# A change to a kernel

A Trainium2 kernel in Tile. Each change is traced through the code before it is run; then its result is given, and at the end why.

## The inputs

From the reference program:

~~~python
D_MODEL = 1024
BATCH = 1
SEQ = 1024
DEPTH = 1
D_MIX = D_MODEL
D_LRU = 512
LRU_BLOCKS = 8
LRU_BLOCK_W = D_LRU // LRU_BLOCKS
LRU_C = 8.0
D_GDN = D_MIX - D_LRU
GDN_HEADS = 4
GDN_HEAD_DIM = D_GDN // GDN_HEADS
CONV_W = 4
CHUNK = 64
N_GROUPS = 4
EXPERTS_PER_GROUP = 8
N_EXPERTS = N_GROUPS * EXPERTS_PER_GROUP
TOP_K = 2
D_EXPERT = 512
MOE_BLOCK = 256
D_PLE = 256
EPS = 1e-6
IN_COLS = 2 * D_LRU + 4 * D_GDN + 2 * GDN_HEADS
kernel_name = 'hymba_rglru_gdn_hmoe_layer'
~~~

The reference program's inputs, by name, type and shape:

~~~text
x: float32 [1, 1024, 1024]
p: float32 [1, 1, 1024, 256]
norm_mix: float32 [1, 1024]
w_in: float32 [1, 1024, 3080]
lru_conv_w: float32 [1, 4, 512]
lru_conv_b: float32 [1, 512]
lru_wa: float32 [1, 8, 64, 64]
lru_ba: float32 [1, 512]
lru_wi: float32 [1, 8, 64, 64]
lru_bi: float32 [1, 512]
lru_lambda: float32 [1, 512]
lru_out_norm: float32 [1, 512]
gdn_conv_w: float32 [1, 4, 1536]
gdn_a_log: float32 [1, 4]
gdn_dt_bias: float32 [1, 4]
gdn_out_norm: float32 [1, 128]
w_out: float32 [1, 1024, 1024]
norm_ffn: float32 [1, 1024]
w_router_group: float32 [1, 1024, 4]
b_router_group: float32 [1, 4]
w_router_expert: float32 [1, 1024, 32]
b_router_expert: float32 [1, 32]
w_exp_gate: float32 [1, 32, 1024, 512]
w_exp_up: float32 [1, 32, 1024, 512]
w_exp_down: float32 [1, 32, 512, 1024]
norm_ple: float32 [1, 1024]
w_ple_gate: float32 [1, 1024, 1024]
w_ple: float32 [1, 256, 1024]
norm_final: float32 [1024]
~~~

## The kernel

This version passes the check below. Parts that the changes do not touch are left out, as marked.

~~~python
from contextlib import ExitStack
import concourse.bass as bass
import concourse.tile as tile
from concourse import mybir
from concourse._compat import with_exitstack
from concourse.masks import make_identity
F32 = mybir.dt.float32
F32R = mybir.dt.float32r
I32 = mybir.dt.int32
AF = mybir.ActivationFunctionType
OP = mybir.AluOpType
AX = mybir.AxisListType
P = 128
S = 1024
D = 1024
NT = S // P
KT = D // P
COLS = 3080
DL = 512
NH = 4
NE = 32
NG = 4
EPG = 8
DE = 512
DP = 256
EPS = 1e-6
NEG = -30000.0
EXPERTS = [g * EPG + i for i in range(EPG) for g in range(NG)]
BATCHES = ((0, 2), (2, 4), (4, 6), (6, 8))
NB = 4
FILL = 3
ORDERED = {mybir.EngineType.PE, mybir.EngineType.Activation, mybir.EngineType.DVE, mybir.EngineType.Pool}
def newton_rsqrt(nc, pool, x, n, tag, bufs=2):
    r = pool.tile([P, n], F32, tag=tag + "_r", bufs=bufs)
    t = pool.tile([P, n + (n == 1)], F32, tag=tag + "_t")
# ... lines 36 to 47 left out
def log1p_unit(nc, pool, e, n, tag):
    d = pool.tile([P, n], F32, tag=tag + "_d")
    s = pool.tile([P, n], F32, tag=tag + "_s")
    q = pool.tile([P, n], F32, tag=tag + "_q")
# ... lines 52 to 60 left out
def bcast_rows(ap, n, off=0):
    return bass.AP(tensor=ap.tensor, offset=ap.offset + off, ap=[[0, P], [1, n]])
def cols(ap, n, off=0):
    return bass.AP(tensor=ap.tensor, offset=ap.offset + off, ap=[[1, P], [P, n]])
@with_exitstack
def layer(ctx, tc, x, p, norm_mix, w_in, lru_conv_w, lru_conv_b, lru_wa, lru_ba, lru_wi, lru_bi,
# ... lines 67 to 70 left out
    cst = ctx.enter_context(tc.tile_pool(name="cst", bufs=1, reuse_waits="tile"))
    ps = ctx.enter_context(tc.tile_pool(name="ps", bufs=8, space=bass.MemoryType.PSUM))
    drm = ctx.enter_context(tc.tile_pool(name="drm", bufs=1, space=bass.MemoryType.DRAM))
    sm = ctx.enter_context(tc.tile_pool(name="sm", bufs=2, reuse_waits="tile"))
    def bank():
        b = ps.tile([P, 512], F32, tag="ps")
        return b
    ident = cst.tile([P, P], F32, name="ident")
    make_identity(nc, ident)
    ones = cst.tile([P, P], F32, name="ones")
    nc.gpsimd.memset(ones, 1.0)
    tri = cst.tile([P, P], F32, name="tri")
    nc.gpsimd.affine_select(tri, ones, pattern=[[1, P]], base=0, channel_multiplier=-1,
                            compare_op=OP.is_ge, fill=0.0)
    low = cst.tile([P, P], F32, name="low")
    nc.gpsimd.affine_select(low, ones, pattern=[[-1, P]], base=0, channel_multiplier=1,
                            compare_op=OP.is_gt, fill=0.0)
    neg = cst.tile([P, P], F32, name="neg")
    nc.vector.tensor_scalar(neg, tri, -1.0, -NEG, op0=OP.add, op1=OP.mult)
    h_d = drm.tile([NT, P, D], F32, name="h_d")
    xn_d = drm.tile([S, D], F32, name="xn_d")
    zs_d = drm.tile([NT, P, DL], F32, name="zs_d")
    u_d = drm.tile([P, NT, NH, P], F32, name="u_d")
    at_d = drm.tile([NT, P, NH, P], F32, name="at_d")
    r_d = drm.tile([P, NT, NH, P], F32, name="r_d")
    q_d = drm.tile([P, NT, NH, P], F32, name="q_d")
    mid = ctx.enter_context(ExitStack())
    g_p = mid.enter_context(tc.tile_pool(name="g_p", bufs=1, reuse_waits="tile"))
    ba = g_p.tile([P, NT, 8], F32, name="ba")
    yl = g_p.tile([P, 4, S], F32, name="yl")
    lss = g_p.tile([P, NT], F32, name="lss")
    pj = ExitStack()
    xp = pj.enter_context(tc.tile_pool(name="xp", bufs=1, reuse_waits="tile"))
    xh = xp.tile([P, KT, S], F32R, name="xh")
    xl = xp.tile([P, KT, S], F32R, name="xl")
    wp = pj.enter_context(tc.tile_pool(name="wp", bufs=2, reuse_waits="tile"))
    wv = w_in[0].rearrange("(k p) c -> p k c", p=P)
    zst = ExitStack()
    zp = zst.enter_context(tc.tile_pool(name="zp", bufs=1, side="right", reuse_waits="tile"))
    xtp = zst.enter_context(tc.tile_pool(name="xt", bufs=3, side="right", reuse_waits="tile"))
    wz = zp.tile([P, KT, 520], F32, name="wz")
    wzh = zp.tile([P, KT, 520], F32R, name="wzh")
    wzl = zp.tile([P, KT, 520], F32R, name="wzl")
    gmix = zp.tile([P, D], F32, name="gmix")
    def load_x(t):
        xt = xtp.tile([P, D], F32, tag="xt")
        nc.sync.dma_start(xt, x[0, t * P:(t + 1) * P, :])
        return xt
    xts = {0: load_x(0)}
    grow = zp.tile([1, D], F32, name="grow")
# ... lines 121 to 127 left out
    VEC = ((lru_conv_w, 16), (gdn_conv_w, 48), (lru_conv_b, 4), (lru_ba, 4), (lru_bi, 4), (lru_lambda, 4),
           (lru_out_norm, 4), (gdn_out_norm, 1), (norm_ffn, 8), (norm_ple, 8))
    NV = sum(n for _, n in VEC)
    vrow = zp.tile([NV, P], F32, name="vrow")
# ... lines 132 to 135 left out
    vec = cst.tile([P, NV], F32, name="vec")
# ... lines 137 to 140 left out
    alog = cst.tile([P, NH], F32, name="alog")
    dtb = cst.tile([P, NH], F32, name="dtb")
    vecs += [(alog, bcast_rows(gdn_a_log, NH)), (dtb, bcast_rows(gdn_dt_bias, NH))]
    def softplus(src, n, tag, sign):
        e = sm.tile([P, n], F32, tag=tag + "e", bufs=1)
        m = sm.tile([P, n], F32, tag=tag + "m", bufs=1)
        nc.vector.tensor_scalar(m, src, -1.0, None, op0=OP.mult)
        nc.vector.tensor_tensor(e, src, m, op=OP.min)
        nc.scalar.activation(e, e, AF.Exp)
        l = log1p_unit(nc, sm, e, n, tag)
        nc.vector.tensor_scalar(m, src, sign, 0.0, op0=OP.mult, op1=OP.max)
        o = sm.tile([P, n], F32, tag=tag + "o", bufs=1)
        nc.vector.tensor_add(o, l, m)
        return o
    zero = zp.tile([P, 512], F32, name="zero")
    nc.gpsimd.memset(zero, 0.0)
    streams = []
    def tick(n=1):
        for _ in range(n):
            for g in list(streams):
                if next(g, 0) == 0:
                    streams.remove(g)
    def mm3(o, ah, al, bh, bl, n):
        i = 0
        for a, b in ((ah, bh), (al, bh), (ah, bl)):
            for k in range(n):
                nc.tensor.matmul(o, a(k), b(k), start=(i == 0), stop=(i == 3 * n - 1))
                i += 1
    def mm3_steps(o, ah, al, bh, bl, n):
        i = 0
        for a, b in ((ah, bh), (al, bh), (ah, bl)):
            for k in range(n):
                nc.tensor.matmul(o, a(k), b(k), start=(i == 0), stop=(i == 3 * n - 1))
                i += 1
                if i == 3 * n // 2:
                    yield 1
    def h4(b):
        return b.rearrange("p (h i) -> p h i", h=NH)
    def x_norm(t):
        xt = xts[t]
        if t + 1 < NT:
            xts[t + 1] = load_x(t + 1)
        junk = xtp.tile([P, D], F32, tag="junk", bufs=1)
        ss = sm.tile([P, 1], F32, tag="ss")
        nc.scalar.activation(junk, xt, AF.Square, accum_out=ss)
        nc.vector.tensor_scalar(ss, ss, 1.0 / D, EPS, op0=OP.mult, op1=OP.add)
        rs = newton_rsqrt(nc, sm, ss, 1, "nx")
        nc.vector.scalar_tensor_tensor(xt, xt, rs, gmix, op0=OP.mult, op1=OP.mult)
    def x_T(t):
        xt = xts[t]
        for half in range(2):
            pt = bank()
            for k in range(4):
                kk = 4 * half + k
                nc.tensor.transpose(pt[:, k * P:(k + 1) * P], xt[:, kk * P:(kk + 1) * P], ident)
            ks, tk = slice(4 * half, 4 * half + 4), slice(t * P, (t + 1) * P)
            nc.scalar.activation(xh[:, ks, tk], h4(pt), AF.Copy)
            nc.vector.tensor_sub(xl[:, ks, tk], h4(pt), xh[:, ks, tk])
    def z_mm(t):
        tk = slice(t * P, (t + 1) * P)
        res = []
        for half in range(2):
            if (t, half) == (0, 1):
                x_T(1)
            pz = bank()
            cs = slice(half * 260, half * 260 + 260)
            mm3(pz[:, :260], lambda k: xh[:, k, tk], lambda k: xl[:, k, tk], lambda k: wzh[:, k, cs],
                lambda k: wzl[:, k, cs], KT)
            res.append(pz)
        return res
    def z_post(t, pzs):
        zt = xtp.tile([P, DL], F32, tag="zt", bufs=2)
        for half, pz in enumerate(pzs):
            w = 260 - 8 * half
            th = xtp.tile([P, 260], F32, tag="th", bufs=2)
            nc.scalar.activation(th[:, :w], pz[:, :w], AF.Tanh, scale=0.5)
            nc.vector.scalar_tensor_tensor(zt[:, half * 260:half * 260 + w], th[:, :w], 1.0,
                                           pz[:, :w], op0=OP.add, op1=OP.mult)
            if half:
                nc.vector.tensor_copy(ba[:, t, :], pz[:, 252:260])
        nc.sync.dma_start(zs_d[t], zt)
    order = []
    order += [2 * DL + base + h * P for base in (512, 0) for h in range(NH)]
    for g in range(4):
        order += [g * P, DL + g * P]
    order += [2 * DL + 1024 + h * P for h in range(NH)]
    raw, ready = {}, {}
    def fetch(i):
        if i < len(order) and i not in raw:
            w = wp.tile([P, KT, P], F32, tag="w", bufs=3)
            nc.sync.dma_start(w, wv[:, :, order[i]:order[i] + P])
            raw[i] = w
    def split(i):
        if i < len(order):
            wh = wp.tile([P, KT, P], F32R, tag="wh")
            wl = wp.tile([P, KT, P], F32R, tag="wl")
            nc.scalar.activation(wh, raw[i], AF.Copy)
            nc.vector.tensor_sub(wl, raw[i], wh)
            ready[i] = wh, wl
    x_norm(0)
    for k in range(0, KT, 2):
        nc.scalar.activation(wzh[:, k:k + 2, :], wz[:, k:k + 2, :], AF.Copy)
        (nc.vector, nc.gpsimd)[k // 2 % 2].tensor_sub(wzl[:, k:k + 2, :], wz[:, k:k + 2, :], wzh[:, k:k + 2, :])
    x_T(0)
    x_norm(1)
    for t in range(NT):
        if t + 2 < NT:
            x_norm(t + 2)
        else:
            fetch(t + 2 - NT)
        pzs = z_mm(t)
        if t + 2 < NT:
            x_T(t + 2)
        else:
            split(t + 2 - NT)
        z_post(t, pzs)
        if t == 2:
            for dst, src in vecs:
                nc.sync.dma_start(dst, src)
    pvec = bank()
    nc.tensor.transpose(pvec[:, 0:NV], vrow, ident[0:NV, 0:NV])
    nc.vector.tensor_copy(vec, pvec[:, 0:NV])
    c8 = cst.tile([P, 4], F32, name="c8")
    sc8 = cst.tile([P, 4], F32, name="sc8")
    spl = softplus(lam, 4, "spl", -1.0)
    nc.vector.tensor_scalar(c8, spl, -4.0, None, op0=OP.mult)
    nc.vector.tensor_scalar(sc8, spl, 4.0, None, op0=OP.mult)
    hba = cst.tile([P, 2, 4], F32, name="hba")
    nc.vector.tensor_scalar(hba[:, 0, :], ba_, 0.5, None, op0=OP.mult)
    nc.vector.tensor_scalar(hba[:, 1, :], bi_, 0.5, None, op0=OP.mult)
    for m in (r_d, q_d):
        nc.sync.dma_start(m.rearrange("p c h i -> p c (h i)"), zero[:, None, :].to_broadcast([P, NT, NH * P]))
    zst.close()
    cv = pj.enter_context(tc.tile_pool(name="cv", bufs=2, reuse_waits="tile"))
    kvs = ExitStack()
    kqp = kvs.enter_context(tc.tile_pool(name="kqp", bufs=1, side="right", reuse_waits="tile"))
    kq = kqp.tile([P, NH, 2, S], F32, name="kq")
    def proj(i, post):
        fetch(i + 2)
        wh, wl = ready.pop(i)
        for half in range(2):
            hs = slice(half * 512, half * 512 + 512)
            pp = bank()
            mm3(pp, lambda k: wh[:, k, :], lambda k: wl[:, k, :], lambda k: xh[:, k, hs],
                lambda k: xl[:, k, hs], KT)
            post(half, pp)
            tick()
        if i + 2 < len(order):
            split(i + 2)
    def padder():
        pre = cv.tile([P, S + 3], F32, tag="pre")
        nc.gpsimd.memset(pre[:, 0:3], 0.0)
        def post(half, pp):
            nc.scalar.activation(pre[:, 3 + half * 512:515 + half * 512], pp, AF.Copy)
        return pre, post
    def conv(pre, w, g, dst, t0=0, n=S):
        for j in range(1, 4):
            nc.vector.scalar_tensor_tensor(dst, pre[:, t0 + j:t0 + j + n], w[:, j, g:g + 1], dst,
                                           op0=OP.mult, op1=OP.add)
    def qkv(m, h, g, pre, dst, t0=0, n=S):
        dst = dst[:, t0:t0 + n]
        if m == 2 and n == S:
            nc.scalar.activation(dst, pre[:, t0:t0 + n], AF.Copy, scale=cvg[:, 0, g:g + 1])
        else:
            nc.vector.tensor_scalar(dst, pre[:, t0:t0 + n], cvg[:, 0, g:g + 1], None, op0=OP.mult)
        conv(pre, cvg, g, dst, t0, n)
        if n == S:
            th = cv.tile([P, S], F32, tag="tnh", bufs=1)
        else:
            th = bank()
            if m == 2:
                yield 1
        nc.scalar.activation(th, dst, AF.Tanh, scale=0.5)
        if m == 2 or n == S:
            yield 1
        nc.vector.scalar_tensor_tensor(dst, th, 1.0, dst, op0=OP.add, op1=OP.mult)
        if m < 2:
            if t0 == 0:
                sqt[:] = [sqp.tile([P, S], F32R, tag=tag, name=tag) for tag in ("sh", "sl")]
            sh, sl = (a[:, t0:t0 + n] for a in sqt)
            nc.scalar.activation(th, dst, AF.Square)
            nc.scalar.activation(sh, th, AF.Copy)
            nc.vector.tensor_sub(sl, th, sh)
            yield 1
            for half in range(t0 // 512, (t0 + n) // 512):
                for i, sq in enumerate((sh, sl)):
                    nc.tensor.matmul(kss[half][0:2 * NH, :], row8[:, m * NH + h, :],
                                     sq[:, half * 512 - t0:half * 512 - t0 + 512],
                                     start=(added[half] == 0), stop=(added[half] == 4 * NH - 1))
                    added[half] += 1
            if t0 + n == S:
                summed.append(1)
    summed, sqt, added = [], [], [0, 0]
    sqs = ExitStack()
    sqp = sqs.enter_context(tc.tile_pool(name="sq", bufs=1, side="right", reuse_waits="tile"))
    row8f = sqp.tile([P, 2 * NH, 2 * NH], F32, name="row8f")
    nc.gpsimd.memset(row8f, 0.0)
    for j in range(2 * NH):
        nc.gpsimd.memset(row8f[:, j, j:j + 1], 1.0)
    row8 = sqp.tile([P, 2 * NH, 2 * NH], F32R, name="row8")
    nc.vector.tensor_copy(row8, row8f)
    kss = [bank(), bank()]
    for m in range(2):
        for h in range(NH):
            pre, post = padder()
            g = (512, 0)[m] // P + h
            def halves_of(half, pp, h=h, pre=pre, post=post, g=g):
                post(half, pp)
                streams.append(qkv(1, h, g, pre, kq[:, h, 1, :], half * 512, 512))
            last = (m, h) == (1, NH - 1)
            proj(4 * m + h, halves_of if last else post)
            if not last:
                streams.append(qkv(m, h, g, pre, kq[:, h, m, :]))
    N32 = NT * NH
    def small(name):
        b = g_p.tile([P, NT, NH], F32, name=name)
        return b, b.rearrange("p t h -> p (t h)")
    beta, beta_f = small("beta")
    nc.scalar.activation(beta, ba[:, :, 0:NH], AF.Tanh, scale=0.5)
    nc.vector.tensor_scalar(beta_f, beta_f, 0.5, 0.5, op0=OP.mult, op1=OP.add)
    dec, dec_f = small("dec")
    nc.vector.tensor_add(dec, ba[:, :, NH:], dtb[:, None, :].to_broadcast([P, NT, NH]))
    spa = softplus(dec_f, N32, "spa", 1.0)
    ea = cst.tile([P, NH], F32, name="ea")
    nc.scalar.activation(ea, alog, AF.Exp)
    nc.vector.tensor_scalar(ea, ea, -1.0, None, op0=OP.mult)
    nc.vector.tensor_mul(dec, spa.rearrange("p (t h) -> p t h", h=NH), ea[:, None, :].to_broadcast([P, NT, NH]))
    egc, egc_f = small("egc")
    negc, negc_f = small("negc")
    egl, egl_f = small("egl")
    elc, elc_f = small("elc")
    ks2 = g_p.tile([P, 2, NT, NH], F32, name="ks2")
    ks2_f = ks2.rearrange("p m t h -> p (m t h)")
    rq, rq_f = small("rq")
    nk, nk_f = small("nk")
    bp, bp_f = small("bp")
    by, by_f = small("by")
    def scalars():
        pg = bank()
        nc.tensor.matmul(pg[:, 0:N32], tri, dec_f, start=True, stop=True)
        nc.tensor.matmul(pg[:, N32:2 * N32], ones, dec_f, start=True, stop=True)
        nc.tensor.matmul(pg[:, 2 * N32:3 * N32], low, dec_f, start=True, stop=True)
        nc.scalar.activation(egc_f, pg[:, 0:N32], AF.Exp)
        nc.vector.tensor_scalar(negc_f, egc_f, -1.0, None, op0=OP.mult)
        nc.scalar.activation(egl_f, pg[:, N32:2 * N32], AF.Exp)
        nc.scalar.activation(elc_f, pg[:, 2 * N32:3 * N32], AF.Exp)
        pk = bank()
        for half, o in enumerate(kss):
            ksr = gd.tile([2 * NH, 512], F32, tag="ksr")
            nc.scalar.activation(ksr, o[0:2 * NH, :], AF.Copy)
            for t in range(4):
                nc.tensor.transpose(pk[:, (4 * half + t) * 8:(4 * half + t) * 8 + 8], ksr[:, t * P:(t + 1) * P],
                                    ident[0:2 * NH, 0:2 * NH])
        nc.vector.tensor_scalar(ks2, pk[:, 0:NT * 8].rearrange("p (t m h) -> p m t h", t=NT, m=2), 0.25, EPS,
                                op0=OP.mult, op1=OP.add)
        rsk = newton_rsqrt(nc, sm, ks2_f, 2 * N32, "nk")
        nc.vector.tensor_scalar(rq_f, rsk[:, N32:], 0.5 * P ** -0.5, None, op0=OP.mult)
        nc.vector.tensor_mul(nk_f, rsk[:, :N32], ks2_f[:, :N32])
        nc.vector.reciprocal(bp_f, ks2_f[:, :N32])
        nc.vector.scalar_tensor_tensor(bp_f, bp_f, 0.25, beta_f, op0=OP.mult, op1=OP.mult)
        nc.vector.tensor_mul(by_f, bp_f, elc_f)
    gst = ExitStack()
    gd = gst.enter_context(tc.tile_pool(name="gd", bufs=1, reuse_waits="tile"))
    dech = gd.tile([P, NT, NH], F32R, name="dech")
    decl = gd.tile([P, NT, NH], F32R, name="decl")
    nc.vector.tensor_copy(dech, dec)
    nc.vector.tensor_sub(decl, dec, dech)
    lowr = gd.tile([P, P], F32R, name="lowr")
    nc.vector.tensor_copy(lowr, low)
    def blocks(t, d):
        t = t[:]
        return bass.AP(tensor=t.tensor, offset=t.offset + 32 * d * S * NH + 32 * d,
                       ap=[[P, 32], [S * NH, 32], [1, 32]])
    def chunk_a(c):
        cs = slice(c * P, (c + 1) * P)
        pr = bank()
        for k, part in enumerate((dech, decl)):
            gl = gd.tile([P, NH, P], F32R, tag="gl", bufs=2)
            nc.gpsimd.tensor_mul(gl, tri[:, None, :].to_broadcast([P, NH, P]),
                                 part[:, c, :, None].to_broadcast([P, NH, P]))
            nc.tensor.matmul(h4(pr), lowr, gl, start=(k == 0), stop=(k == 1))
        dd = gd.tile([P, NH, P], F32, tag="dd")
        nc.vector.tensor_tensor(dd, h4(pr), neg[:, None, :].to_broadcast([P, NH, P]), op=OP.min)
        nc.scalar.activation(dd, dd, AF.Exp)
        pks = []
        for hp in range(2):
            pk = bank()
            for j in range(2):
                h = 2 * hp + j
                nc.tensor.matmul(pk[:, j * 256:j * 256 + 256], kq[:, h, 0, cs], kq[:, h, :, cs],
                                 start=True, stop=True)
            pks.append(pk.rearrange("p (j m i) -> p j m i", j=2, m=2))
        return dd, pks
    def chunk_b(c, dd, pks):
        at = gd.tile([P, NH, P], F32, tag="at", bufs=1)
        U = gd.tile([P, NH, P], F32, tag="U")
        for hp, p4 in enumerate(pks):
            nc.vector.tensor_mul(at[:, 2 * hp:2 * hp + 2, :], p4[:, :, 1, :], dd[:, 2 * hp:2 * hp + 2, :])
            for j in range(2):
                h = 2 * hp + j
                nc.vector.scalar_tensor_tensor(U[:, h, :], p4[:, j, 0, :], bp[:, c, h:h + 1], dd[:, h, :],
                                               op0=OP.mult, op1=OP.mult)
        nc.gpsimd.affine_select(U, U, pattern=[[0, NH], [1, P]], base=0, channel_multiplier=-1,
                                compare_op=OP.is_gt, fill=0.0)
        nc.sync.dma_start(at_d[c], at)
        nc.sync.dma_start(u_d[:, c], U)
    solved = []
    def within():
        while len(summed) < 8:
            yield 1
        scalars()
        yield 1
        prev = None
        for c in range(NT):
            cur = chunk_a(c)
            if prev:
                chunk_b(c - 1, *prev)
            prev = cur
            yield 1
        chunk_b(NT - 1, *prev)
        gst.close()
        sv = gst.enter_context(tc.tile_pool(name="sv", bufs=1, reuse_waits="tile"))
        ub = sv.tile([P, 32, 32], F32, tag="ub")
        rb = sv.tile([P, 32, 32], F32, tag="rb")
# ... lines 465 to 470 left out
        for j in range(31, 0, -1):
            n = 32 - j
            tb = sv.tile([P, 256], F32, tag="tb")
# ... lines 474 to 486 left out
    def lru(g, pre, ge):
        xc = lr.tile([P, S], F32, tag="xc")
# ... lines 489 to 493 left out
        for m in range(2):
            gt = lr.tile([P, S], F32, tag=f"gt{m}")
# ... lines 496 to 502 left out
        a = lr.tile([P, S], F32, tag="a")
# ... lines 504 to 532 left out
    for g in range(4):
        pre, post = padder()
        proj(8 + 2 * g, post)
        if g == 0:
            while len(summed) < 8:
                tick()
            sqs.close()
            lr = lrs_.enter_context(tc.tile_pool(name="lr", bufs=1, side="right", reuse_waits="tile"))
            wbd = lr.tile([P, 2, 4, P], F32, name="wbd")
            nc.gpsimd.memset(wbd, 0.0)
            ysq = lr.tile([P, S], F32, name="ysq")
# ... lines 544 to 547 left out
        ge = lr.tile([P, S], F32, tag="ge", bufs=2)
# ... lines 549 to 551 left out
    vT, held = None, []
    rws = ExitStack()
    wo = w_out[0].rearrange("(k p) c -> p k c", p=P)
    for h in range(NH):
        pre, post = padder()
        def halves_of(half, pp, h=h, pre=pre, post=post):
            post(half, pp)
            streams.append(qkv(2, h, 8 + h, pre, vT[:, h, :], half * 512, 512))
# ... lines 560 to 562 left out
        if h == 1:
# ... lines 564 to 566 left out
            vp = kvs.enter_context(tc.tile_pool(name="vp", bufs=1, side="right", reuse_waits="tile"))
            vT = vp.tile([P, NH, S], F32, name="vT")
            rwp = rws.enter_context(tc.tile_pool(name="rw", bufs=1, side="right", reuse_waits="tile"))
            rw = rwp.tile([P, 4, D], F32, name="rw")
# ... lines 571 to 584 left out
    def split_wo(pool, raw, fast):
        wh = pool.tile([P, 4, D], F32R, tag="woh")
        wl = pool.tile([P, 4, D], F32R, tag="wol")
        for k in range(4):
            nc.scalar.activation(wh[:, k], raw[k], AF.Copy)
            (nc.vector if k >= fast else nc.gpsimd).tensor_sub(wl[:, k], raw[k], wh[:, k])
        return wh, wl
    wop = mid.enter_context(tc.tile_pool(name="wo", bufs=2, reuse_waits="tile"))
    ops = ExitStack()
    op = ops.enter_context(tc.tile_pool(name="op", bufs=8, reuse_waits="tile"))
    w2s = ExitStack()
    wo2 = w2s.enter_context(tc.tile_pool(name="wo2", bufs=1, reuse_waits="tile"))
    tkv = cst.tile([P, 2, NT, 3], F32, name="tkv")
    io128 = cst.tile([P, 2 * P], F32, name="io128")
    nc.gpsimd.iota(io128, pattern=[[1, 2 * P]], base=0, channel_multiplier=0, allow_small_or_imprecise_dtypes=True)
    BIG = 1e30
    rt = wop
    io32 = rt.tile([P, NE], F32, name="io32", bufs=1)
    nc.gpsimd.iota(io32, pattern=[[1, NE]], base=0, channel_multiplier=0, allow_small_or_imprecise_dtypes=True)
    io32b = rt.tile([P, NE], F32, name="io32b", bufs=1)
    nc.vector.tensor_scalar(io32b, io32, 99.0, None, op0=OP.add)
    trs = rt.tile([P, P], F32, name="trs", bufs=1)
    nc.vector.tensor_sub(trs, tri, ident)
    base = rt.tile([P, NE], F32, name="base", bufs=1)
# ... lines 609 to 613 left out
    def lru_parts(t):
        yh = wop.tile([P, 4, P], F32R, tag="yh")
        yo = wop.tile([P, 4, P], F32R, tag="yo")
        for g in range(4):
            nc.scalar.activation(yh[:, g, :], yl[:, g, t * P:(t + 1) * P], AF.Copy, scale=lon[:, g:g + 1])
            nc.vector.scalar_tensor_tensor(yo[:, g, :], yl[:, g, t * P:(t + 1) * P], lon[:, g:g + 1],
                                           yh[:, g, :], op0=OP.mult, op1=OP.subtract)
        return yh, yo
# ... lines 622 to 624 left out
    def lru_out():
        parts = parts0
        for t in range(NT):
            yh, yo = parts
            xt = wop.tile([P, D], F32, tag="ht")
# ... lines 630 to 641 left out
    def by_tile(a):
        return a.rearrange("p (q k) -> p k q", k=KT)
    fill = lru_out()
    gffn = wop.tile([P, D], F32, name="gffn", bufs=1)
    wr = wop.tile([P, KT, 36], F32, name="wr", bufs=1)
    br = wop.tile([P, 36], F32, name="br", bufs=1)
    idx = cst.tile([P, 2, 2, NE], I32, name="idx")
    gts = cst.tile([P, 2, NE], F32, name="gts")
    cnt = cst.tile([P, NE], I32, name="cnt")
    pos = cst.tile([P, 2, NT], F32, name="pos")
    NOV = 15
    ovb = cst.tile([P, NOV], F32, name="ovb")
    ove = cst.tile([P, NOV], I32, name="ove")
    novi = cst.tile([P, 1], I32, name="novi")
    y_d = drm.tile([2 * S, D], F32, name="y_d")
# ... lines 657 to 660 left out
    ch = chs.enter_context(tc.tile_pool(name="ch", bufs=2, reuse_waits="tile"))
    m1 = ch.tile([P, P], F32, name="m1", bufs=1)
    m2 = ch.tile([P, P], F32, name="m2", bufs=1)
# ... lines 664 to 668 left out
    St0 = ch.tile([P, NH, P], F32, tag="St")
    nc.gpsimd.memset(St0, 0.0)
    def cr(t, off):
        return t.rearrange("p h (a i) -> p h a i", a=2)[:, :, :, off:off + 32]
    inv, tok, outs, chained = {}, {}, {}, []
    def combine(c):
        cs = slice(c * P, (c + 1) * P)
        kc = ch.tile([P, NH, P], F32, tag="kc")
        vc = ch.tile([P, NH, P], F32, tag="vc")
        R = ch.tile([P, NH, P], F32, tag="R")
        Q = ch.tile([P, NH, P], F32, tag="Q")
        U = ch.tile([P, NH, P], F32, tag="U")
        at = ch.tile([P, NH, P], F32, tag="at")
        nc.sync.dma_start(U, u_d[:, c])
        nc.sync.dma_start(Q, q_d[:, c])
        C1 = ch.tile([P, NH, P], F32, tag="C1", bufs=1)
# ... lines 685 to 702 left out
        V = ch.tile([P, NH, P], F32, tag="V", bufs=1)
# ... lines 704 to 716 left out
        V2 = ch.tile([P, NH, 64], F32, tag="V2", bufs=1)
# ... lines 718 to 725 left out
    def chain():
        St = St0
        for c in range(NT):
# ... lines 729 to 735 left out
            if c == 3:
                grow = wop.tile([P, D], F32, tag="xn", name="grow")
# ... lines 738 to 754 left out
            y = ch.tile([P, NH, P], F32, tag="y", bufs=1)
            y2 = ch.tile([P, NH, P], F32, tag="y2", bufs=1)
# ... lines 757 to 761 left out
            o = op.tile([P, NH, P], F32, tag="o")
            nc.vector.tensor_mul(o, h4(pq), egc[:, c, :, None].to_broadcast([P, NH, P]))
            yield 1
            if c < NT - 1:
# ... lines 766 to 768 left out
                Sn = ch.tile([P, NH, P], F32, tag="St")
# ... lines 770 to 782 left out
    def norm_gate(c, o):
        os = sm.tile([P, NH], F32, tag="os")
        zt = ch.tile([P, NH, P], F32, tag="zt", bufs=1)
        nc.sync.dma_start(zt, zs_d[c].rearrange("p (h i) -> p h i", h=NH))
        jk = ch.tile([P, P], F32, tag="jk", bufs=1)
# ... lines 788 to 800 left out
    def out_prep(c):
        o = gated[c]
        ht = wop.tile([P, D], F32, tag="ht")
        nc.sync.dma_start(ht, h_d[c])
        pt = bank()
        for h in range(NH):
            nc.tensor.transpose(pt[:, h * P:(h + 1) * P], o[:, h, :], ident)
        gh = wop.tile([P, NH, P], F32R, tag="yh")
        gl = wop.tile([P, NH, P], F32R, tag="yo")
        nc.scalar.activation(gh, h4(pt), AF.Copy, scale=gon)
        nc.vector.scalar_tensor_tensor(gl, h4(pt), gon, gh, op0=OP.mult, op1=OP.subtract)
        prepared[c] = gh, gl, ht
    def out_mm(c, n):
        gh, gl, ht = prepared[c]
        ns = slice(n * 512, n * 512 + 512)
        pp = bank()
        mm3(pp, lambda k: gh[:, k, :], lambda k: gl[:, k, :], lambda k: oh3[:, k, ns], lambda k: ol3[:, k, ns], 4)
        return pp
    def out_add(c, n, pp):
        ht = prepared[c][2]
        ns = slice(n * 512, n * 512 + 512)
        nc.vector.tensor_add(ht[:, ns], ht[:, ns], pp)
        if n == 1:
            nc.sync.dma_start(h_d[c], ht)
    xns, rss, xfs, lps = {}, {}, {}, {}
    def ffn_sq(c):
        xns[c] = wop.tile([P, D], F32, tag="xn", name="xn")
        rss[c] = sm.tile([P, 1], F32, tag="ss", name="ss")
        nc.scalar.activation(xns[c], prepared[c][2], AF.Square, accum_out=rss[c])
    def ffn_T(c, half):
        ht = prepared[c][2]
        pt = bank()
        for k in range(4):
            kk = 4 * half + k
            nc.tensor.transpose(pt[:, k * P:(k + 1) * P], ht[:, kk * P:(kk + 1) * P], ident)
        xf = wop.tile([P, 4, P], F32, tag="xf")
        nc.scalar.activation(xf, h4(pt), AF.Copy)
        xfs[c, half] = xf
    def ffn_rs(c):
        ss = rss[c]
        nc.vector.tensor_scalar(ss, ss, 1.0 / D, EPS, op0=OP.mult, op1=OP.add)
        rss[c] = newton_rsqrt(nc, sm, ss, 1, "nx")
    def ffn_logits(c, half):
        if half == 0:
            lps[c] = bank()
        for k in range(4):
            kk = 4 * half + k
            nc.tensor.matmul(lps[c][:, 0:36], xfs[c, half][:, k, :], wr[:, kk, :],
                             start=(kk == 0), stop=(kk == KT - 1))
    def ffn_lgs(c):
        nc.vector.scalar_tensor_tensor(lgs[:, c, :], lps[c][:, 0:36], rss[c], br, op0=OP.mult, op1=OP.add)
    def ffn_xn(c, eng, queue=nc.sync):
        xn, ht = xns[c], by_tile(prepared[c][2])
        xk, gk = (a.rearrange("p (k q) -> p k q", k=KT) for a in (xn, gffn))
        if eng is nc.scalar:
            eng.activation(xk, ht, AF.Copy, scale=rss[c])
            nc.gpsimd.tensor_mul(xn, xn, gffn)
        else:
            eng.scalar_tensor_tensor(xk, ht, rss[c], gk, op0=OP.mult, op1=OP.mult)
        queue.dma_start(xn_d[c * P:(c + 1) * P, :], xn)
    lgs = rt.tile([P, NT, 36], F32, name="lgs", bufs=1)
    tables = []
    routed = []
    def route(t0, t1):
        T = t1 - t0
        def tl(n, tag):
            b = (rt if t1 < NT else rt2).tile([P, NB, n], F32, tag="r" + tag, bufs=1)
            return b[:, 0:T]
        def along(x, n):
            return x.to_broadcast([P, T, n])
        def first_max(v, n, tag):
            m, c, i, o = tl(1, tag + "m"), tl(n, "c"), tl(1, tag + "i"), tl(n, tag + "o")
            nc.vector.tensor_reduce(m, v, axis=AX.X, op=OP.max)
            nc.vector.tensor_tensor(c, v, along(m, n), op=OP.is_equal)
            nc.vector.scalar_tensor_tensor(c, c, -99.0, io32b[:, None, 0:n].to_broadcast([P, T, n]),
                                           op0=OP.mult, op1=OP.add)
            nc.vector.tensor_reduce(i, c, axis=AX.X, op=OP.min)
            nc.vector.tensor_tensor(o, io32[:, None, 0:n].to_broadcast([P, T, n]), along(i, n), op=OP.is_equal)
            return m, i, o
        lgg, lge = lgs[:, t0:t1, 0:NG], lgs[:, t0:t1, NG:]
        gm, gi, go = first_max(lgg, NG, "g")
        ge, pg = tl(NG, "ge"), tl(1, "pg")
# ... lines 883 to 895 left out
        M = tl(NE, "M")
# ... lines 897 to 909 left out
        nc.vector.scalar_tensor_tensor(pg, m2, 1.0, pg, op0=OP.add, op1=OP.mult)
        nc.vector.reciprocal(tkv[:, 0, t0:t1, 2:3], pg)
        nc.vector.tensor_mul(tkv[:, 1, t0:t1, 2:3], tkv[:, 0, t0:t1, 2:3], m2)
        rk = tl(NE, "rk")
        nc.vector.tensor_add(rk, pr3[:, 0:T], base[:, None, :].to_broadcast([P, T, NE]))
# ... lines 915 to 917 left out
        for k, (o, i) in enumerate(((o1, i1), (o2, i2))):
            rr = tl(1, f"rr{k}")
            nc.vector.tensor_mul(em, o, rk)
            nc.vector.reduce_sum(rr, em, axis=AX.X)
            pool = rt2 if k and t0 >= NT - 4 else rt
            vals = pool.tile([P, NB, 3, NE], F32, tag="vals", bufs=1)
            sls = []
            for t in range(T):
                nc.vector.tensor_mul(vals[:, t], o[:, t:t + 1, :].to_broadcast([P, 3, NE]),
                                     tkv[:, k, t0 + t, :, None].to_broadcast([P, 3, NE]))
            if t1 < NT:
                yield 1
            for t in range(T):
                sl = pool.tile([P, 2 * P], F32, tag="sl", bufs=2)
                nc.vector.tensor_scalar(sl, io128, rr[:, t], None, op0=OP.is_equal)
                sls.append(sl)
            if t1 < NT:
                yield 1
            for t, sl in enumerate(sls):
                for b in range(2):
                    nc.tensor.matmul(tables[b][:, 0:3 * NE], sl[:, b * 96:b * 96 + P],
                                     vals[:, t].rearrange("p v e -> p (v e)"),
                                     start=(t0 + t == 0 and k == 0), stop=(t0 + t == NT - 1 and k == 1))
            nc.vector.scalar_tensor_tensor(pos[:, k, t0:t1, None], i, float(S), rr, op0=OP.mult, op1=OP.add)
            if t1 < NT:
                yield 1
        routed.extend(range(t0, t1))
    comb = [combine(0), combine(1)]
    next(comb[0])
# ... lines 947 to 954 left out
    def beside(g):
        i = 0
        while next(g, 0):
            yield 1
            i += 1
            if not chained and i % FILL == 0:
                yield 1
# ... lines 962 to 967 left out
    wo3 = w2bs.enter_context(tc.tile_pool(name="wo3", bufs=1, reuse_waits="tile"))
    mw = ctx.enter_context(tc.tile_pool(name="mw", bufs=6, side="right", reuse_waits="tile"))
    raw = []
    for k in (4, 6):
        w = mw.tile([P, 2048], F32, tag="w")
# ... lines 973 to 990 left out
    def ring_tile(dt=F32):
        pool, tag = ring.pop(0)
        ring.append((pool, tag))
        w = pool.tile([P, 2048], dt, tag=tag, name="w", bufs=6 if pool is mw else 1)
        return w
    def raw_half(n=1):
        for _ in range(n):
            if halves:
                src = halves.pop()
                w = ring_tile()
                nc.sync.dma_start(w.rearrange("p (k c) -> p k c", k=src.shape[1]), src)
                raws.append(w)
    def next_raw(n):
        w = raws[0:n]
        del raws[0:n]
        return w
# ... lines 1007 to 1015 left out
    def step(r, n=1):
        for _ in range(n):
            if r is not None:
                next(r, 0)
# ... lines 1020 to 1056 left out
    rt2 = mid.enter_context(tc.tile_pool(name="rt2", bufs=1, reuse_waits="tile"))
    s0 = ctx.enter_context(tc.tile_pool(name="s0", bufs=1, side="right", reuse_waits="tile"))
    MORE = 9
    ring[0:0] = [(s0, f"w{i}") for i in range(MORE)]
    xg2 = [s0.tile([P, D], F32, name=f"xg{i}") for i in range(2)]
# ... lines 1062 to 1085 left out
    def gather(xg, idx, rows=slice(0, P)):
        nc.gpsimd.indirect_dma_start(out=xg[rows], out_offset=None, in_=xn_d[:],
                                     in_offset=bass.IndirectOffsetOnAxis(ap=idx[rows], axis=0),
                                     bounds_check=S - 1, oob_is_err=False)
    def of_rows(e, f, lo=0, hi=96):
        if hi - lo == 32:
            f(slice(0, hi))
        else:
            half = lo + (hi - lo) // 64 * 32
            with tc.If(rows_[e] > half) as more:
                of_rows(e, f, half, hi)
            with more.Else():
                of_rows(e, f, lo, half)
    def index(dst, src):
        f = rt.tile([P, 2 * NE], F32, tag="ixf")
        nc.vector.tensor_scalar(f, src, 0.0, 8192.0, op0=OP.is_equal, op1=OP.mult)
        nc.vector.scalar_tensor_tensor(dst, src, -1.0, f, op0=OP.add, op1=OP.add)
    def slots_of(e, b, v):
        return idx[:, b, v, EXPERTS[e]:EXPERTS[e] + 1]
# ... lines 1105 to 1111 left out
    nb = rt.tile([P, NE], F32, name="nb", bufs=1)
# ... lines 1113 to 1115 left out
    cum = rt.tile([P, NE], F32, name="cum", bufs=1)
    onr = rt.tile([P, NE], F32, name="onr", bufs=1)
# ... lines 1118 to 1120 left out
    cmp = rt.tile([P, NOV, NE], F32, name="cmp", bufs=1)
    nc.vector.tensor_tensor(cmp, cum[:, None, :].to_broadcast([P, NOV, NE]),
                            io32[:, 0:NOV, None].to_broadcast([P, NOV, NE]), op=OP.is_le)
    oe = rt.tile([P, NOV], F32, name="oe", bufs=1)
# ... lines 1125 to 1130 left out
    nc.vector.scalar_tensor_tensor(ovb, oe, float(S), ovb, op0=OP.mult, op1=OP.add)
    mid.close()
    scat = []
    def scatter(y, idx, rows=slice(0, P)):
        i = nc.gpsimd.indirect_dma_start(out=y_d[:], out_offset=bass.IndirectOffsetOnAxis(ap=idx[rows], axis=0),
                                         in_=y[rows], in_offset=None, bounds_check=2 * S - 1, oob_is_err=False)
        for j in scat:
            tc.declare_no_dep(i.ins, j.ins, reason="each slot has a row of its own")
        scat.append(i)
    def high_low():
        return (mo.tile([P, KT, P], F32R, tag="xh", name="xh"), lo_p.tile([P, KT, P], F32R, tag="xl", name="xl"))
    def split_T(src):
        n = KT
        th, tl = high_low()
        for k0 in range(0, n, 4):
            pt = bank()
            for k in range(4):
                nc.tensor.transpose(pt[:, k * P:(k + 1) * P], src[:, (k0 + k) * P:(k0 + k + 1) * P], ident)
            nc.scalar.activation(th[:, k0:k0 + 4], h4(pt), AF.Copy)
            nc.vector.tensor_sub(tl[:, k0:k0 + 4], h4(pt), th[:, k0:k0 + 4])
        return th, tl
    def by_four(a):
        return a.rearrange("p (q k) -> p k q", k=4)
    def other(r):
        return slice(64, 128) if r.start == 0 else slice(0, 64)
    def pairs(xT, n, r, of, inside):
        pb = bank()
        for k in range(n):
            if k == n // 2:
                inside()
            for m, rows in enumerate((r, other(r))):
                nc.tensor.matmul(pb[rows], xT[:, k], of(k, m), start=(k == 0), stop=(k == n - 1))
        return pb
    def nothing():
        pass
    def gate_up(xT, r, w, inside=nothing):
        return pairs(xT, KT, r, lambda k, m: w[2 * (k // 4) + 1 - m][:, k % 4 * 512:k % 4 * 512 + 512], inside)
    def gated_up(dst, r, pb, gt):
        nc.scalar.activation(dst, pb[other(r)], AF.Silu)
        nc.vector.scalar_tensor_tensor(dst, dst, gt, pb[r], op0=OP.mult, op1=OP.mult)
    def down(hT, r, w, y, inside=nothing):
        pb = pairs(hT, 4, r, lambda k, m: w[k // 2][:, k % 2 * D + 512 * m:k % 2 * D + 512 * m + 512], inside)
        nc.vector.tensor_copy(y[:, 0:512], pb[r])
        nc.scalar.activation(y[:, 512:], pb[other(r)], AF.Copy)
    def mm_quarters(xT, n, of, inside):
        pb = bank()
        for k in range(n):
            if k == n // 2:
                inside()
            for m in range(2):
                j = 2 * m + k % 2
                nc.tensor.matmul(pb[32 * j:32 * j + 32], xT[:, k], of(k, m), start=(k < 2), stop=(k >= n - 2),
                                 tile_position=(0, 32 * j))
        return pb
    def gate_up_32(xT, w, inside):
        return mm_quarters(xT, KT, lambda k, m: w[2 * (k // 4) + m][:, k % 4 * 512:k % 4 * 512 + 512], inside)
    def gated_up_32(dst, u, pb, gt):
        nc.scalar.activation(dst, pb[0:32], AF.Copy)
        nc.scalar.activation(u, pb[64:96], AF.Copy)
        nc.vector.tensor_add(dst, pb[32:64], dst)
        nc.vector.scalar_tensor_tensor(u, u, 1.0, pb[96:128], op0=OP.mult, op1=OP.add)
        nc.scalar.activation(dst, dst, AF.Silu)
        nc.vector.scalar_tensor_tensor(dst, dst, gt, u, op0=OP.mult, op1=OP.mult)
    def down_32(hT, w, y, inside):
        pb = mm_quarters(hT, 4, lambda k, m: w[k // 2][:, k % 2 * D + 512 * m:k % 2 * D + 512 * m + 512], inside)
        for m in range(2):
            nc.scalar.activation(y[:, 512 * m:512 * m + 512], pb[64 * m:64 * m + 32], AF.Copy)
        for m in range(2):
            ms = slice(512 * m, 512 * m + 512)
            nc.vector.tensor_add(y[:, ms], pb[64 * m + 32:64 * m + 64], y[:, ms])
    mo = ctx.enter_context(tc.tile_pool(name="mo", bufs=2, reuse_waits="tile"))
    LATE = 4
    ring[0:0] = [(mo, f"w{i}") for i in range(LATE)]
    gs2 = [mo.tile([P, DE], F32, name=f"gs{i}", bufs=1) for i in range(2)]
# ... lines 1205 to 1208 left out
    def open_mx():
        nonlocal mx, xo, yo
        mx = mst.enter_context(tc.tile_pool(name="mx", bufs=1, reuse_waits="tile"))
        xo = mx.tile([64, D], F32, name="xo")
        nc.gpsimd.memset(xo, 0.0)
        yo = mx.tile([P, D], F32, name="yo")
    n_, rows_, x2_, go_, hT_, wd_ = {}, {}, {}, {}, {}, {}
    LO, MID = slice(0, 64), slice(64, 96)
    def count(e):
        if e < NE:
            c = cnt[0:1, EXPERTS[e]:EXPERTS[e] + 1]
            why = "a count of tokens, only compared"
            n_[e] = nc.values_load(c, engines=(mybir.EngineType.PE, mybir.EngineType.Activation,
                                               mybir.EngineType.DVE),
                                   skip_runtime_bounds_check_because=why)
            rows_[e] = nc.values_load(c, engines=(mybir.EngineType.Pool,), skip_runtime_bounds_check_because=why)
    def fetch_xo(e):
        if e < NE:
            with tc.If(rows_[e] > 96):
                gather(xo, slots_of(e, 1, 0), LO)
    def fetch_x(e):
        if e < NE:
            of_rows(e, lambda s: gather(xg2[e % 2], slots_of(e, 0, 0), s))
    def further():
        n_ov = nc.values_load(novi[0:1, 0:1], min_val=0, max_val=NOV)
        with tc.tile_pool(name="ov", bufs=1) as ov, tc.If(n_ov > 0), tc.For_i(0, n_ov, 1):
            re = nc.values_load(ove[0:1, 0:1], min_val=0, max_val=NE - 1)
            row = ov.tile([P, 512], F32, tag="go")
# ... lines 1237 to 1239 left out
            for k in range(2):
                for t in range(NT):
                    sl = row[:, P * (1 + n % 3):P * (2 + n % 3)]
                    nc.vector.tensor_scalar(sl, row[:, 0:P], pos[:, k, t:t + 1], None, op0=OP.is_equal)
                    nc.tensor.matmul(pt[:, 0:3], sl, tkv[:, k, t, :], start=(n == 0), stop=(n == 15))
                    n += 1
            ixf = ov.tile([P, 2], F32, tag="ixf")
            ixi = ov.tile([P, 2], I32, tag="ixi")
            gt = ov.tile([P, 1], F32, tag="gt")
# ... lines 1249 to 1251 left out
            xg = ov.tile([P, D], F32, tag="xg")
            nc.gpsimd.memset(xg, 0.0)
            gather(xg, ixi[:, 0:1])
            def turned(src, n):
                t = ov.tile([P, KT, P], F32, tag="x2")
                for k0 in range(0, n, 4):
                    pt = bank()
                    for k in range(4):
                        nc.tensor.transpose(pt[:, k * P:(k + 1) * P], src[:, (k0 + k) * P:(k0 + k + 1) * P], ident)
                    nc.scalar.activation(t[:, k0:k0 + 4], h4(pt), AF.Copy)
                return t
            def piece(v, k, c):
                w = ov.tile([P, 512], F32, tag="w", bufs=2)
                nc.sync.dma_start(w, v[bass.ds(re, 1), :, k, c * 512:c * 512 + 512])
                return w
            x2 = turned(xg, KT)
            pg, pu = bank(), bank()
            gs = ov.tile([P, DE], F32, tag="go")
# ... lines 1270 to 1274 left out
            gp = ov.tile([P, DE], F32, tag="gp")
# ... lines 1276 to 1284 left out
            sh = ov.tile([P, NOV], F32, tag="sh")
            shi = ov.tile([P, NOV], I32, tag="shi")
            nc.vector.tensor_copy(sh, ovb)
            nc.vector.tensor_copy(ovb[:, 0:NOV - 1], sh[:, 1:NOV])
            nc.vector.tensor_copy(shi, ove)
            nc.vector.tensor_copy(ove[:, 0:NOV - 1], shi[:, 1:NOV])
# ... lines 1291 to 1298 left out
    def x_T(e):
        if e < NE:
            x2_[e] = mo.tile([P, KT, P], F32, tag="xh", name="x2")
# ... lines 1302 to 1311 left out
    def few_T(pool, src, n, tag):
        t = pool.tile([P, n, 64], F32, tag=tag, name=tag)
        pt = bank()[:, 0:n * 64].rearrange("p (k i) -> p k i", k=n)
        for k in range(n):
            b = by_four(src)[:, k] if n == 4 else src[0:64, k * P:(k + 1) * P]
            nc.tensor.transpose(pt[:, k], b, ident[0:64, 0:64])
        nc.scalar.activation(t, pt, AF.Copy)
        return t
    def gate_of(e, b, r):
        return gts[r, b, EXPERTS[e]:EXPERTS[e] + 1]
    pp, pr = [], []
    def p_T():
        t = len(pp)
        if t % 4 == 0:
            pr[:] = high_low()
        ph, pl = (x[:, 2 * (t % 4):2 * (t % 4) + 2] for x in pr)
        pb = bank()
        for k in range(2):
            nc.tensor.transpose(pb[:, k * P:(k + 1) * P], praw[:, t * DP + k * P:t * DP + (k + 1) * P], ident)
        p3 = pb[:, 0:DP].rearrange("p (k i) -> p k i", k=2)
        nc.scalar.activation(ph, p3, AF.Copy)
        nc.vector.tensor_sub(pl, p3, ph)
        pp.append((ph, pl))
    def parts(w, g=None):
        wh, wl = ring_tile(F32R), ring_tile(F32R)
        if g is None:
            nc.scalar.activation(wh, w, AF.Copy)
            nc.vector.tensor_sub(wl, w, wh)
        else:
            for k in range(2):
                ks = slice(k * D, k * D + D)
                nc.scalar.activation(wh[:, ks], w[:, ks], AF.Copy, scale=g[:, k:k + 1])
                nc.vector.scalar_tensor_tensor(wl[:, ks], w[:, ks], g[:, k:k + 1], wh[:, ks],
                                               op0=OP.mult, op1=OP.subtract)
        return [a.rearrange("p (k c) -> p k c", k=2) for a in (wh, wl)]
# ... lines 1347 to 1349 left out
    for e in range(NE + 1):
        if e < NE:
# ... lines 1352 to 1354 left out
            def past_96():
                with tc.If(n_[e] > 96):
                    go_[e] = mo.tile([64, DE], F32, tag="go", name="go")
                    pb = gate_up(few_T(mx, xo, KT, "xo2"), LO, w)
                    gated_up(go_[e], LO, pb, gate_of(e, 1, LO))
            def past_64():
                with tc.If(n_[e] > 64):
                    pb = gate_up_32(x2[:, :, MID], w, past_96)
                    gated_up_32(gs[MID], yo[MID, 0:DE], pb, gate_of(e, 0, MID))
# ... lines 1364 to 1371 left out
        if e > 0:
            w = next_raw(2)
            y = mx.tile([P, D], F32, tag="y", name="y", bufs=2)
            def past_96():
                with tc.If(n_[e - 1] > 96):
                    down(few_T(mx, go_[e - 1], 4, "ho2"), LO, w, yo[LO])
            def past_64():
                with tc.If(n_[e - 1] > 64):
                    down_32(hT_[e - 1][:, :, MID], w, y[MID], past_96)
# ... lines 1381 to 1385 left out
        if e < NE:
# ... lines 1387 to 1389 left out
            hT_[e] = mo.tile([P, 4, P], F32, tag="h2", name="h2")
# ... lines 1391 to 1400 left out
    with tc.tile_pool(name="tl", bufs=2, reuse_waits="tile") as tl:
# ... lines 1402 to 1412 left out
        def y_load(t):
            if t < NT:
                if t < 3:
                    yt[t] = ring_tile()
                y0s[t], y1s[t] = yt[t % 3][:, 0:D], yt[t % 3][:, D:]
                for m, y in enumerate((y0s[t], y1s[t])):
                    nc.sync.dma_start(y, y_d[m * S + t * P:m * S + (t + 1) * P, :])
        def y_sum(t, eng=nc.gpsimd):
            if t < NT:
                eng.tensor_add(y0s[t], y0s[t], y1s[t])
        def y_add(t):
            if t < NT:
                nc.vector.tensor_add(hs[t], hs[t], y0s[t])
        def y_sq(t):
            if t < NT:
                ss = tl.tile([P, 1], F32, tag="ssy", bufs=3)
                sss[t] = ss
                nc.scalar.activation(y0s[t], hs[t], AF.Square, scale=D ** -0.5, accum_out=ss)
        def y_rs(t):
            if t < NT:
                nc.vector.tensor_scalar(sss[t], sss[t], EPS, None, op0=OP.add)
                sss[t] = newton_rsqrt(nc, tl, sss[t], 1, "ny", bufs=4)
# ... lines 1435 to 1477 left out
        def pieces(t):
            b = (0, 512, 1024) if t + 1 < NT else (0, 512, 768, 1024)
            return [slice(i, j) for i, j in zip(b, b[1:])]
        def gated(t, n, ns, pg):
            if n == 0:
                ss = tl.tile([P, 3], F32, tag="ss2")
                ssq[t] = ss
            sg = tl.tile([P, 512], F32, tag="sg")
            sg = sgs[t, n] = sg[:, 0:ns.stop - ns.start]
            nc.scalar.activation(sg, pg, AF.Sigmoid, scale=sss[t])
            (nc.vector if (t, n) >= (NT - 1, 1) else nc.gpsimd).tensor_mul(sg, sg, pws[t][:, ns])
        def added(t, n, ns):
            nc.vector.tensor_add(hs[t][:, ns], hs[t][:, ns], sgs[t, n])
        def squared(t, n, ns, pg):
            nc.scalar.activation(pg, hs[t][:, ns], AF.Square, scale=D ** -0.5, accum_out=ssq[t][:, n:n + 1])
            if n == 1:
                nc.vector.scalar_tensor_tensor(ssq[t][:, 0:1], ssq[t][:, 0:1], EPS, ssq[t][:, 1:2],
                                               op0=OP.add, op1=OP.add)
# ... lines 1496 to 1511 left out
        for t in range(NT):
            xh, xl = x2s[t]
            for n, ns in enumerate(pieces(t)):
# ... lines 1515 to 1518 left out
                if n == 0:
# ... lines 1520 to 1523 left out
                    y_load(t + 4)
                    added(t, 0, ns)
                    y_rs(t + 2)
                    y_sum(t + 3)
                    y_add(t + 3)
                else:
                    if n == 1:
                        y_sq(t + 3)
                    added(t, n, ns)
                squared(t, n, ns, pg)
                if t + 1 == NT:
                    nc.gpsimd.tensor_mul(hs[t][:, ns], hs[t][:, ns], gfin[:, ns])
        last(NT - 1)
_INS = ['x', 'p', 'norm_mix', 'w_in', 'lru_conv_w', 'lru_conv_b', 'lru_wa', 'lru_ba', 'lru_wi', 'lru_bi',
# ... lines 1538 to 1540 left out
_OUTS = [((1, 1024, 1024), 'float32')]
def kernel(**inputs):
# ... lines 1543 to 1549 left out
    for name in _INS:
        a = _np.ascontiguousarray(inputs[name])
        arrays[f"in_{name}_dram"] = a
        args.append(nc.dram_tensor(f"in_{name}_dram", a.shape, _mybir.dt.from_np(a.dtype), kind="ExternalInput").ap())
    for i, (shape, dtype) in enumerate(_OUTS):
        dt = _mybir.dt.from_np(_np.dtype(dtype))
        args.append(nc.dram_tensor(f"out_{i}_dram", shape, dt, kind="ExternalOutput").ap())
# ... lines 1557 to 1561 left out
~~~

## The check

Each version is built for the chip and then run in the instruction-level simulator with its race detector on. The run must end, and the outputs must be finite and agree with the reference within bounds. A version can fail by a data race, a semaphore race, a deadlock, NaN or inf, wrong values, a read of memory that it has not written, or a refusal by the build. The simulator fills memory that was never written with NaN and refuses most reads of bytes that still belong to an earlier tile. Tile gives a tile its slot at its first write; tiles of one tag take their slots in the order in which the code first writes them, while other ready work may be reordered; a deadlock over slots is found when the kernel is built.

## Change 1, to the kernel above

~~~diff
--- before.py
+++ after.py
@@ -316,8 +316,8 @@
         nc.vector.scalar_tensor_tensor(dst, th, 1.0, dst, op0=OP.add, op1=OP.mult)
         if m < 2:
             if t0 == 0:
-                sqt[:] = [sqp.tile([P, S], F32R, tag=tag, name=tag) for tag in ("sh", "sl")]
-            sh, sl = (a[:, t0:t0 + n] for a in sqt)
+                sqt[m, h] = [sqp.tile([P, S], F32R, tag=tag, name=tag) for tag in ("sh", "sl")]
+            sh, sl = (a[:, t0:t0 + n] for a in sqt[m, h])
             nc.scalar.activation(th, dst, AF.Square)
             nc.scalar.activation(sh, th, AF.Copy)
             nc.vector.tensor_sub(sl, th, sh)
@@ -330,7 +330,7 @@
                     added[half] += 1
             if t0 + n == S:
                 summed.append(1)
-    summed, sqt, added = [], [], [0, 0]
+    summed, sqt, added = [], {}, [0, 0]
     sqs = ExitStack()
     sqp = sqs.enter_context(tc.tile_pool(name="sq", bufs=1, side="right", reuse_waits="tile"))
     row8f = sqp.tile([P, 2 * NH, 2 * NH], F32, name="row8f")
~~~

### Trace

1. The hunks, in order.
   - Hunk 1 stores the pair of `sqp` tiles (tags `"sh"`, `"sl"`, `[P, S]` F32R) under `sqt[m, h]` instead of replacing one shared list. It also takes `sh, sl` from that key.
   - Hunk 2 makes `sqt` a dict. `summed`, `added`, the `sq` pool (`bufs=1`), the shapes and the PSUM tiles `kss` are untouched.

2. Does every key exist before it is looked up? Full-width streams are `qkv(m, h, g, pre, kq[:, h, m, :])` with `t0 = 0`, so they set their own key. The two half streams come from `halves_of`, which passes `qkv(1, h, ..., half * 512, 512)` with `h=3`. Both use key `(1, 3)`, and the `t0 = 512` one only reads it. The `t0 = 0` one is appended first and ticked first, so no KeyError arises. Streams with `m == 2` skip the block. No inner loop rebinds `m` or `h`.

3. First trips. `proj` calls `post(half, pp); tick()` per half, and the full stream is appended after `proj` returns. A full stream with `m < 2` has three steps:
   - step 1 up to the tanh (`if m == 2 or n == S: yield 1`);
   - step 2 makes `sh, sl` and writes them, then yields;
   - step 3 issues four matmuls into `kss`.

   Stream (0,0) takes step 1 in `proj(1)` half 0, step 2 in half 1 and step 3 in `proj(2)` half 0. Stream (0,1) writes its pair in `proj(2)` half 1, after those reads. With one slot per tag the release falls before the next first write. These trips behave the same under either form of `sqt`.

4. The last trip, (1,3), is different. With `n = 512` and `m = 1` a half stream passes neither early yield, since `th = bank()` and `m == 2 or n == S` is false. It therefore reaches the tile creation in its first step.
   - `proj(7)` half 0, tick over [(1,1), (1,2), half0]: (1,1) step 3 reads its pair. (1,2) step 1 does tanh only. half0 step 1 creates pair (1,3) and writes columns 0:512.
   - `proj(7)` half 1, tick over [(1,2), half0, half1]: (1,2) step 2 creates its own pair and writes all 1024 columns. half0 step 2 multiplies pair (1,3) columns 0:512 into `kss[0]`. half1 step 1 writes columns 512:1024.
   - `proj(8)` half 0: (1,2) step 3 multiplies into `kss[0]` and `kss[1]`. half1 step 2 multiplies into `kss[1]`.

   So the pair of (1,3) is first written before the pair of (1,2).

5. Which pair does half1 write? Before the change the shared list held the pair of (1,2) at that moment, so half1 wrote its columns 512:1024. Pair (1,3) then had half0's matmuls as its last access and could be released. That reuse overwrites head 2's second-half squares before (1,2) step 3 reads them, so that code's sums for `m=1`, head 2 look mixed. Whether the later per-head work in the left-out `norm_gate` hides this is not shown, and it does not matter for the changed order. After the change half1 takes `sqt[1, 3]`, so pair (1,3) is live until half1's matmuls.

6. Can the single slot serve both? The release of a tile depends on all of its accessors. The chain for tag `"sh"` is:
   - (1,2)'s `nc.scalar.activation(sh, th, AF.Copy)` is the first write of the second `"sh"` tile. It needs the slot of pair (1,3), so it waits for half1's copy and half1's matmul on `kss[1]`.
   - half1's matmul accumulates into `kss[1]` after (1,2)'s matmul there. Counts for `kss[1]`: after (1,1), `added[1]` is 12; (1,2) takes 12 and 13; half1 takes 14 and 15, the last with `stop` true. Both touch the same rows and columns of one bank, so their order is a dependence.
   - (1,2)'s matmul reads its `sh`, and so waits for (1,2)'s copy.

   This returns to the start and closes a cycle.

7. Could reordering escape it? half1's square and copy might move ahead of (1,2)'s copy, since half1 has its own `th` bank. The matmul cannot move, because the `kss[1]` accumulation edge fixes it behind (1,2)'s. Giving the slot to (1,2) first is ruled out, because tiles of one tag are first written in code order and half0's write precedes. `bufs=1` on `sq` leaves no second slot. Tag `"sl"` repeats the same cycle.

8. Other places. Space is unchanged, since tags and shapes are the same. `summed` would still reach 8, and `sqs.close()` follows only then. No other operand or engine changed.

9. Weighing. The keying gives head 3's second half its proper tile, but it stretches that tile's life past the first write of head 2's tile in the same single slot. The cycle holds on every schedule and is met while slots are assigned, before any value is computed. The forecast is a deadlock over the `"sh"`/`"sl"` slot, found by the build.

Verdict before the run: it deadlocks (chance of passing: 4 in 100).

### Result

The version deadlocked.

~~~text
DeadlockException: Deadlock detected!
Tile gl_1767 (needed by I-1768, InstTensorTensor from kernel.py::419) is waiting for a slot of tag 'gl' (without tag= or offset=, a tile's tag is its name) of pool 'gd' (bufs=2); all of that tag's slots are held by gl_1707, gl_1710.
Tile sh_1533 (needed by I-1536, InstActivation from kernel.py::322) is waiting for a slot of tag 'sh' (without tag= or offset=, a tile's tag is its name) of pool 'sq' (bufs=1); all of that tag's slots are held by sh_1501.
Tile wh_1722 (needed by I-1724, InstActivation from kernel.py::237) is waiting for a slot of tag 'wh' (without tag= or offset=, a tile's tag is its name) of pool 'wp' (bufs=2); all of that tag's slots are held by wh_1450, wh_1550.
Tile pre_2131 (needed by I-2132, InstMemset from kernel.py::292) is waiting for a slot of tag 'pre' (without tag= or offset=, a tile's tag is its name) of pool 'cv' (bufs=2); all of that tag's slots are held by pre_1605, pre_1874.
Tile w_1995 (needed by I-1996, InstDMACopy from kernel.py::231) is waiting for a slot of tag 'w' (without tag= or offset=, a tile's tag is its name) of pool 'wp' (bufs=3); all of that tag's slots are held by w_1607, w_1738, w_1876.
If the tiles on a line above must be live at the same time, raise bufs= for their tag or give some of them another tag.
  line 1557, in kernel: with _tile.TileContext(nc) as tc:
~~~

## Trying a fix

Step 6 of the trace found this fault: `sh_1533`, needed by I-1536 at line 322, is the pair of (1,2), and `sh_1501`, holding the one slot of pool 'sq' (bufs=1), is that of (1,3). Both must be live, so each tag needs a second slot.

~~~diff
--- before.py
+++ after.py
@@ -317,5 +317,5 @@
         if m < 2:
             if t0 == 0:
-                sqt[m, h] = [sqp.tile([P, S], F32R, tag=tag, name=tag) for tag in ("sh", "sl")]
+                sqt[m, h] = [sqp.tile([P, S], F32R, tag=tag, name=tag, bufs=2) for tag in ("sh", "sl")]
             sh, sl = (a[:, t0:t0 + n] for a in sqt[m, h])
             nc.scalar.activation(th, dst, AF.Square)
~~~

The pair of (1,2) can take the slot of (1,1), whose matmuls come earlier in code, while (1,3) keeps its own; no third pair is live. The risk is space: two tags at 4 KiB more make 8 KiB per partition. Pool `sq` then needs about 16.5 KiB, yet `lr`, opened in its place while `gd` is still open, holds at least 32 KiB. The keyed squares only correct a sum, so values should hold. Chance of passing: 92 in 100.

The patched version passed the check.

The run confirms that the patched version builds, fits and passes with `bufs=2` for `sh` and `sl`; it was not run on a chip. The patch cures the fault for the check and keeps the keying whole. It adds no order. It gives up 8 KiB per partition while `sq` is open. The pass does not separately measure the space totals or show that head 2's sum was wrong before. No other printed place needs mending.

## Why change 1 failed

A slot is free for the next tile of its tag only after its holder's last access. The order of the matmuls into `kss[1]` comes from the code. The kernel before the change escaped the cycle because its shared list sent the second half of (1,3) into (1,2)'s pair, so (1,3)'s pair was free after the first half's matmuls.

On a chip. The build stops while the instructions are being ordered, so no program exists and nothing reaches a chip.

The trace in hindsight. Step 6 decided it: one slot, two live pairs and the fixed order into `kss[1]`; step 4 supplied the inverted creation order. The result settles step 7's doubt whether reordering escapes, and confirms `bufs=1` on `sq`. Step 5's mixing of head 2's q squares in the kernel before the change is read from the code, and no message reports it. Whether `norm_gate` hides it rests on left-out lines. The patched version does not have it, since the half streams there write only their own pair.

To carry over. When a change makes interleaved generators keep separate tiles where they shared a handle, list the order in which tiles of each tag are first written, and check, for each tile that waits for a slot, that the last access of the holder of that slot does not have to follow, through any dependence or an engine's queue order, an access to the waiting tile.
